# A change to a kernel

A Trainium2 kernel in Tile. Each change is traced through the code before it is run; then its result is given, and at the end why.

## The inputs

From the reference program:

~~~python
D_MODEL = 1024
BATCH = 1
SEQ = 256
DEPTH = 1
RET_HEADS = 4
RET_DK = 256
RET_DV = 512
RET_CHUNK = 128
RET_QK_W = RET_HEADS * RET_DK
RET_V_W = RET_HEADS * RET_DV
ATT_GROUPS = ((128, 1), (512, 4), (2048, 16))
N_ATT_GROUPS = len(ATT_GROUPS)
ATT_HEADS_PER_GROUP = 4
ATT_HEAD_DIM = 128
ATT_GROUP_W = ATT_HEADS_PER_GROUP * ATT_HEAD_DIM
N_ATT_HEADS = N_ATT_GROUPS * ATT_HEADS_PER_GROUP
REL_BUCKETS = 32
REL_MAX_DIST = 2048
D_FF = 4 * D_MODEL
N_BRANCHES = 2
RMS_EPS = 1e-6
GN_EPS = 1e-5
ROPE_BASE = 10000.0
IN_SIZES = ([RET_QK_W, RET_QK_W, RET_V_W, RET_V_W]
            + [ATT_GROUP_W] * (3 * N_ATT_GROUPS)
            + [D_MODEL] * N_BRANCHES)
IN_COLS = sum(IN_SIZES)
IN_OFFSETS = [sum(IN_SIZES[:i + 1]) for i in range(len(IN_SIZES) - 1)]
DEPTH_2 = 2
MLA_HEADS = 8
MLA_NOPE = 64
MLA_ROPE = 32
MLA_V = 64
MLA_Q_RANK = 256
MLA_KV_RANK = 128
Q_BLOCK = 128
POS_MAX_OFFSET = 4096
MLSTM_HEADS = 4
MLSTM_DH = 64
MLSTM_CHUNK = 64
M_INIT = -1e30
TOP_K = 2
def setup_inputs(seed=0):
    out = dict(first_inputs(seed))
    for name, value in second_inputs(seed + 1).items():
        if name != "x":
            out[name + "_2"] = value
    return out
def setup_inputs(seed=0):
    import zlib
    import numpy as np
    out = dict(_drawn_inputs(seed))
    spreads = {}
    factors = {'norm1_g': 3.435,
     'ret_gn_g': 5.767,
     'ret_gn_b': 5.675,
     'norm2_g': 2.747,
     'mla_q_norm_2': 8.0,
     'mla_kv_norm_2': 8.0,
     'mlstm_norm_2': 8.0,
     'ssd_conv_b_2': 8.0,
     'ssd_d_2': 8.0,
     'ssd_norm_2': 6.902,
     'router_group_b_2': 8.0,
     'router_expert_b_2': 7.161}
    for name, (base, spread) in spreads.items():
        noise = np.random.default_rng([zlib.crc32(name.encode()), seed]).standard_normal(out[name].shape)
        drawn = base * np.exp(spread * noise) if base else spread * noise
        out[name] = __import__('jax').numpy.asarray(drawn.astype(out[name].dtype))
    for name, factor in factors.items():
        out[name] = (out[name] * factor).astype(out[name].dtype)
    return out
~~~

## The kernel

This version passes the check below. Parts that the changes do not touch are left out, as marked.

~~~python
import itertools
import math
from contextlib import ExitStack, nullcontext
import numpy as np
import concourse.bass as bass
import concourse.tile as tile
from concourse import mybir
F32 = mybir.dt.float32
F32R = mybir.dt.float32r
I32 = mybir.dt.int32
AF = mybir.ActivationFunctionType
OP = mybir.AluOpType
AX = mybir.AxisListType
PSUM = bass.MemoryType.PSUM
DRAM = bass.MemoryType.DRAM
D = 1024
T = 256
KB = D // 128
# ... lines 19 to 61 left out
def backwards(ap):
    a = [list(e) for e in ap.ap]
# ... lines 64 to 66 left out
class Kern:
    BANKS = {"mm": "X", "acc": "X", "A": "A", "y": "A", "B": "B", "gu": "B"}
    def __init__(self, tc, ctx, I, out):
        self.tc, self.nc, self.I, self.out = tc, tc.nc, I, out
        self.ctx = ctx
        self.cp = ctx.enter_context(tc.tile_pool(name="cp", bufs=1))
        self.ring = ctx.enter_context(tc.tile_pool(name="ring", bufs=3))
        self.xp = ctx.enter_context(tc.tile_pool(name="xp", bufs=2))
        self.sm = ctx.enter_context(tc.tile_pool(name="sm", bufs=4))
# ... lines 76 to 79 left out
        self.gate = self.mark = None
    def psum(self, on=True):
# ... lines 82 to 88 left out
    def ps(self, *shape, tag="sm"):
        tag = next(self.turns) if tag == "sm" else self.BANKS[tag]
        return self.pp.tile(list(shape), F32, name=self.nm("ps"), tag=tag, bufs=4 if tag == "X" else 2)
# ... lines 92 to 94 left out
    def small(self, *shape, tag="s", bufs=None, dt=F32):
        bufs = bufs or (16 if tag in ("s1", "s2", "s4") else 8)
        return self.sm.tile(list(shape), dt, name=self.nm(tag), tag=tag, bufs=bufs)
    def wraw(self, parts, nkb, n, pool=None, tag="raw", bufs=None, tile=None):
# ... lines 99 to 106 left out
    def wsplit(self, raw, pool=None, wtag="w", bufs=None, later=False):
# ... lines 108 to 122 left out
    def wchunks(self, w, k0, k1, cols, free=None, **own):
        n = sum(c[1] for c in cols)
        step = CH // n
        for kb in range(k0, k1, step):
            m = min(step, k1 - kb)
            parts, o = [], 0
            for src, width in cols:
                parts.append((w[kb * 128 : (kb + m) * 128, src : src + width].rearrange("(k p) n -> p k n", p=128), o))
                o += width
            self.gate = self.mark if free is not None and (kb - k0) // step >= free else None
            hi, lo = self.early.pop(0) if self.early else self.wsplit(self.wraw(parts, m, n), **own)
            self.gate = None
            for j in range(m):
                yield kb + j, hi[:, j, :], lo[:, j, :]
# ... lines 137 to 141 left out
    def proj_nat(self, xT, w, cols, k0=0, k1=KB, tag="mm", apart=False, free=None):
# ... lines 143 to 148 left out
        if apart:
            chunks = list(chunks)
# ... lines 151 to 170 left out
    def proj_wide(self, xT, w, kbs, acc, xk0=0, first=True, last=True, hold=0, after=None, behind=False):
        held = []
# ... lines 173 to 175 left out
        for i, kb in enumerate(kbs):
            self.gate = self.mark if behind else None
            h, l = self.wsplit(self.wraw([(w[kb * 128 : kb * 128 + 128, 0:D].unsqueeze(1), 0)], 1, D))
# ... lines 179 to 185 left out
        for t in range(2 if held else 0):
# ... lines 187 to 189 left out
            if after:
                after(t)
    def held_wide(self, xT, w, kbs, acc, xk0=0):
        held = [self.wsplit(self.wraw([(w[kb * 128 : kb * 128 + 128, 0:D].unsqueeze(1), 0)], 1, D)) for kb in kbs]
        def run(t, c, some=range(len(kbs))):
# ... lines 195 to 199 left out
    def opening(self, l):
# ... lines 201 to 205 left out
        def load(i):
            p, k0, k1 = chunks[i]
            parts, o = [], 0
            for src, width in cols[p]:
                parts.append((w2[k0 * 128 : k1 * 128, src : src + width].rearrange("(k p) n -> p k n", p=128), o))
# ... lines 211 to 222 left out
    def rsqrt(self, dst, src, scale, eps):
        w = 1
        for d in src.shape[1:]:
            w *= d
        t = self.small(*src.shape, tag=f"rsq{w}", bufs=3)
        self.nc.gpsimd.tensor_scalar(t, src, scale, eps, op0=OP.mult, op1=OP.add)
        self.nc.gpsimd.tensor_tensor(dst, t, self.mhalf[:, :w] if len(src.shape) == 2 else
                                     self.mhalf[:, :w].rearrange("p (a b) -> p a b", a=src.shape[1]), op=OP.pow)
    def split_to(self, hi, lo, src):
        return self.nc.scalar.activation(hi, src, AF.Copy), self.nc.vector.tensor_sub(lo, src, hi)
    def transposed(self, x, t, xT, tag="sm"):
# ... lines 234 to 239 left out
        if t == 0:
            self.mark = i[1:]
    def new_T(self, name, dt=F32R):
        return [self.xp.tile([128, KB, 256], dt, name=self.nm(name), tag="xt", bufs=2) for _ in range(2)]
    def new_x(self, name):
        return self.xp.tile([128, 2, D], F32, name=self.nm(name), tag="xn", bufs=2)
    def row(self, pool, ap, n, tag, bufs=1, eng=None):
# ... lines 247 to 249 left out
    def setup(self):
        nc, I = self.nc, self.I
# ... lines 252 to 258 left out
        self.rank = self.cp.tile([128, 4], F32, name="rank")
# ... lines 260 to 266 left out
    def setup_rest(self):
# ... lines 268 to 271 left out
        for g in range(4):
            nc.gpsimd.memset(self.rank[:, g : g + 1], 4.0 - g)
            nc.gpsimd.memset(self.gbase[:, g : g + 1], 128.0 * g)
    def load_cols(self, dst, src, n, tag="sm"):
        nc = self.nc
        r = self.ring.tile([128, CH], F32, name=self.nm("raw"), tag="raw", bufs=RAW_BUFS)[:, :128]
        nc.sync.dma_start(r[:n], src)
# ... lines 279 to 281 left out
    def first(self, done, after):
        nc, I, tc = self.nc, self.I, self.tc
        V, S, G, PE, SY = nc.vector, nc.scalar, nc.gpsimd, nc.tensor, nc.sync
# ... lines 285 to 294 left out
        th = self.small(128, 8, tag="s8")
# ... lines 296 to 301 left out
        def ada_acc(cols, n, rows=8):
            wv = w_ada.rearrange("(p k) n -> p k n", k=8)
            acc = phase.tile([128, 512], F32, name=self.nm("ada"), tag="ada", bufs=2)[:, :n]
            step = CH // n
            raws = []
            for k0 in range(0, 8, step):
                parts, o = [], 0
                for src, width in cols:
                    parts.append((wv[:, k0 : k0 + step, src : src + width], o))
                    o += width
                raw = self.wraw(parts, step, n, pool=phase, tag="araw", bufs=ADA_BUFS if phase is pr else 2)
                raws += [raw[:, k] for k in range(step)]
            def sums():
                for k in range(rows):
# ... lines 316 to 319 left out
                    yield
            return acc, sums(), raws
        mod = self.cp.tile([128, 32], F32, name="mod")
        def ada_cols(which, kb, n, rows=8):
            base = which * 3 * D
            acc, sums, raws = ada_acc([(base + kb * 128, n * 128), (base + D + kb * 128, n * 128)], 2 * n * 128, rows)
            def rest():
# ... lines 327 to 337 left out
            return sums, rest
        gd = self.dp.tile([2, D], F32, name="gate_rows")
        def ada_row(which, j):
            base = (2 + 3 * which) * D + j * 512
            b = phase.tile([1, 512], F32, name=self.nm("arow"), tag="rt" if phase is pr else "arow", bufs=1)
            SY.dma_start(b, I["b_ada"][base : base + 512].unsqueeze(0))
# ... lines 344 to 350 left out
        def ada_block(kb):
            sums, rest = ada_cols(1, kb, 2)
            for _ in sums:
                pass
            rest()
# ... lines 356 to 362 left out
        ssq, rstd = self.small(128, 2, tag="s2"), self.small(128, 2, tag="s2")
# ... lines 364 to 373 left out
        def step(g, n=1):
            for _ in range(n):
                next(g, None)
        with tc.manual_schedule():
# ... lines 378 to 386 left out
            sums, rest = ada_cols(0, 0, len(START[0]), 8 - ADA_PE[0])
            step(sums, 8)
# ... lines 389 to 403 left out
            rest()
            def activations(kb, sums):
# ... lines 406 to 408 left out
                step(sums)
# ... lines 410 to 421 left out
            for i, g in enumerate(START):
                if i:
                    old, qk = qk, split_qk(g[0])
                    rest()
# ... lines 426 to 429 left out
                if i + 1 < len(START):
                    n = START[i + 1]
                    sums, rest = ada_cols(0, n[0], len(n), 8 - ADA_PE[i + 1])
# ... lines 433 to 436 left out
                if raws:
                    queries(g[0], *qk, (1,))
                    qk = self.wsplit(raws[0])
                    step(sums)
# ... lines 441 to 444 left out
                step(sums, 8)
# ... lines 446 to 476 left out
        rT, late = None, None
        for h in range(RET_H):
# ... lines 479 to 503 left out
            if late:
                ret_out(*late)
                late = None
# ... lines 507 to 513 left out
            rs = self.small(128, 2, tag="s2")
# ... lines 515 to 520 left out
            for t in range(2):
                V.tensor_scalar(y[:, t], o[t], mv[:, t, 0:1], rs[:, t : t + 1], op0=OP.subtract, op1=OP.mult)
# ... lines 523 to 535 left out
            if h % 2 == 1:
                late = (rT, (h - 1) * 4)
# ... lines 538 to 554 left out
        ret_out(*late)
        pr_.close()
        pt_ = ExitStack()
        pt = pt_.enter_context(tc.tile_pool(name="pt", bufs=2))
        phase = pt
        o_all, mx_all, den_all = [], [], []
        for g in range(ATT_G):
# ... lines 562 to 575 left out
            mx = pt.tile([128, 4, 2], F32, name=self.nm("mx"), tag="mx", bufs=3)
# ... lines 577 to 579 left out
            for h in range(4):
# ... lines 581 to 584 left out
                V.tensor_tensor_reduce(s[:, 0:256], p[:, 0:256], TB[:, h, :], 1.0, -1e30, OP.add, OP.max, mx[:, h, 1:2])
                V.tensor_tensor_reduce(s[:, 256:384], p[:, 256:384], TB[:, h, 128:256], 1.0, -1e30, OP.add, OP.max, mx[:, h, 0:1])
                V.tensor_scalar(nmx[:, h], mx[:, h], -1.0, None, op0=OP.mult)
# ... lines 588 to 601 left out
            mx_all.append(mx)
# ... lines 603 to 619 left out
        M = self.small(128, 4, 2, tag="s8")
        V.tensor_max(M, mx_all[0], mx_all[1])
        V.tensor_max(M, M, mx_all[2])
        W = [self.small(128, 4, 2, tag="s8") for _ in range(3)]
        tot = self.small(128, 4, 2, tag="s8")
        for g in range(3):
# ... lines 626 to 629 left out
            else:
                tt = self.small(128, 4, 2, tag="s8")
# ... lines 632 to 669 left out
        def residual(dst, src, acc, gate, t, c, ms):
# ... lines 671 to 673 left out
            V.tensor_add(dst[:, t, cs], src[:, t, cs], tmp)
# ... lines 675 to 678 left out
        def rms(rstd, ms):
            t = self.small(128, 1, tag="s1")
            G.tensor_scalar(t, ms[:, 0:1], ms[:, 1:2], 1e-6, op0=OP.add, op1=OP.add)
            G.tensor_tensor(rstd, t, self.mhalf[:, 0:1], op=OP.pow)
        def scaling(ms):
            rstd = self.small(128, 1, tag="s1")
# ... lines 685 to 693 left out
        def modulated(t, p):
# ... lines 695 to 700 left out
            for b in range(2):
                self.mark = self.split_to(h2T[0][:, 4 * b : 4 * b + 4, ts], h2T[1][:, 4 * b : 4 * b + 4, ts], tmp[b])
# ... lines 703 to 728 left out
        self.proj_wide(mT, I["w_o"], list(range(KB - hold)), acc, last=False)
        run = self.held_wide(mT, I["w_o"], list(range(KB - hold, KB)), acc)
        ms = [self.small(128, 2, tag="s2") for _ in range(2)]
# ... lines 732 to 775 left out
        def ff2(f, hh):
            self.proj_wide(hh, I["w_ff2"], list(range(f * 4, f * 4 + 4)), acc, xk0=f * 4, first=f == 0, last=False, behind=f == 0)
# ... lines 778 to 782 left out
        run = self.held_wide(prev, I["w_ff2"], list(range(nf * 4 - 4, nf * 4)), acc, nf * 4 - 4)
        ms = [self.small(128, 2, tag="s2") for _ in range(2)]
        rstd = [self.small(128, 1, tag="s1") for _ in range(2)]
# ... lines 786 to 789 left out
        for i in range(2):
            after("weights", i)()
        with tc.manual_schedule():
# ... lines 793 to 802 left out
            done(0, x2)
            run(1, 1, range(2, 4))
            square(x2, 1, 0, ms[1])
            hi = [after("weights", i) for i in (2, 3)]
# ... lines 807 to 810 left out
            for i in range(4):
                after("product", i)
            final(1, 0)
            final(1, 1)
            for i in range(4, 6):
                after("weights", i)()
            done(1, x2)
            for i in range(4, 6):
                after("product", i)
        pm_.close()
        return x2
    def second_setup(self):
        nc, I = self.nc, self.I
        V, S, G, SY = nc.vector, nc.scalar, nc.gpsimd, nc.sync
# ... lines 825 to 837 left out
        ang = self.small(128, 2, 16, tag="s32")
        kk = self.small(128, 2, 16, tag="s32")
# ... lines 840 to 843 left out
        V.tensor_scalar(kk, kk, big, None, op0=OP.subtract)
# ... lines 845 to 862 left out
        self.gs = pc.tile([128, 2, 40], F32, name="gs")
        for l in range(2):
            for i in range(2):
                c = l * 59 + 43 + 8 * i
                V.tensor_mul(self.gw[:, l, :, i * 20 : i * 20 + 20], self.wr[:, l], p2[:, c : c + 8].unsqueeze(2).to_broadcast([128, 8, 20]))
# ... lines 868 to 870 left out
            V.tensor_copy(self.gs[:, l], p)
            V.tensor_add(self.gs[:, l, 20:40], self.gs[:, l, 20:40], self.rows[:, l, 36:56])
# ... lines 873 to 875 left out
        V = self.nc.vector
# ... lines 877 to 883 left out
    def deviation(self, ssq):
        G = self.nc.gpsimd
        rs, u = self.small(128, 1, tag="s1"), self.small(128, 1, tag="s1")
# ... lines 887 to 889 left out
    def sums(self):
        return tuple(self.small(128, 2, tag="s2") for _ in range(3))
    def layer(self, l, x, xT, rounds, track, done, first=None, after=None):
        nc, I, tc = self.nc, self.I, self.tc
        V, S, G, PE, SY = nc.vector, nc.scalar, nc.gpsimd, nc.tensor, nc.sync
# ... lines 895 to 926 left out
        gt = self.small(128, 2, 16, tag="s32")
        v16 = self.small(128, 2, 16, tag="s32")
# ... lines 929 to 946 left out
        e = self.small(128, 2, 16, tag="s32")
        z = self.small(128, 2, 16, tag="s32")
        z2 = self.small(128, 2, 16, tag="s32")
        S.activation(e, v16, AF.Abs)
        S.activation(e, e, AF.Exp, scale=-1.0)
        V.tensor_scalar(z, e, 2.0, None, op0=OP.add)
# ... lines 953 to 958 left out
        V.scalar_tensor_tensor(e, e, 1.0, z, op0=OP.add, op1=OP.mult)
        V.tensor_scalar(e, e, 2.0, None, op0=OP.mult)
        sp = pa.tile([128, 2, 16], F32, name=self.nm("sp"), tag="sp", bufs=1)
        V.scalar_tensor_tensor(sp, v16, 0.0, e, op0=OP.max, op1=OP.add)
        spv = sp.rearrange("p t (d k h) -> p t d k h", d=2, k=2)
        R = self.small(128, 2, 16, tag="s32")
# ... lines 965 to 1022 left out
        wq = [self.wsplit(self.wraw([(I["mla_w_uq"][l][kb * 128 : kb * 128 + 128].unsqueeze(1), 0)], 1, 768)) for kb in range(2)]
        conv(0, a[0])
        conv(1, a[1])
        for t in range(2):
# ... lines 1027 to 1034 left out
            co = self.rope[:, 0, t].unsqueeze(1).to_broadcast([128, 9, 16])
            si = self.rope[:, 1, t].unsqueeze(1).to_broadcast([128, 9, 16])
# ... lines 1037 to 1043 left out
        uh, ul = self.wsplit(self.wraw([(I["mla_w_ukv"][l].unsqueeze(1), 0)], 1, 1024))
# ... lines 1045 to 1059 left out
        for hp in range(4):
# ... lines 1061 to 1066 left out
            V.tensor_copy(kT[64:96], kr[64:96].unsqueeze(1).to_broadcast([32, 2, 256]))
            kTs.append(kT)
        den = pa.tile([128, 2, 8], F32, name=self.nm("den"), tag="den", bufs=1)
        def attend(hp):
# ... lines 1071 to 1078 left out
            for j in range(2):
# ... lines 1080 to 1083 left out
                mx = self.small(128, 2, tag="s2")
                V.tensor_reduce(mx, p, axis=AX.X, op=OP.max)
                V.tensor_scalar(mx, mx, -(96.0 ** -0.5), None, op0=OP.mult)
                P = pa.tile([128, 2, 256], F32, name=self.nm("P"), tag="cv")
                for t in range(2):
                    S.activation(P[:, t], p[:, t], AF.Exp, bias=mx[:, t : t + 1], scale=96.0 ** -0.5, accum_out=den[:, t, h : h + 1])
# ... lines 1090 to 1105 left out
            V.tensor_mul(H[:, :, hp * 128 : hp * 128 + 128].rearrange("p t (h c) -> p t h c", c=64), p,
                         dr.unsqueeze(3).to_broadcast([128, 2, 2, 64]))
        def decay(d, kind, h):
            m = d * 8 + kind * 4 + h
            q = self.ps(128, 256, tag="B")
            PE.matmul(q, self.sel[:, m : m + 1].to_broadcast([48, 128]), us[:, 0 if kind else 1 + d], start=True, stop=True)
# ... lines 1112 to 1116 left out
            V.scalar_tensor_tensor(L[:, 0:256], q, UC[:, full, m : m + 1], mb, op0=OP.subtract, op1=OP.max)
            V.scalar_tensor_tensor(L[:, 256:384], q[:, hs], UC[:, half, m : m + 1], mh, op0=OP.subtract, op1=OP.max)
# ... lines 1119 to 1158 left out
        def space_end(g):
            gc = slice(g * 128, g * 128 + 128)
            ssq = self.small(128, 2, tag="s2")
            rst = self.small(128, 2, tag="s2")
# ... lines 1163 to 1176 left out
        def bulk(i):
            for _ in range(2):
                if i < 4:
                    kb, hw, lw = next(qk_)
# ... lines 1181 to 1184 left out
                else:
                    kb, hw, lw = next(vo_)
# ... lines 1187 to 1217 left out
        def heads_T(b):
# ... lines 1219 to 1221 left out
            if b < 4:
                self.split_to(hT[0][:, b], hT[1][:, b], p[:, 0])
            else:
                gain = p2[:, 35 + b : 36 + b]
                S.activation(hT[0][:, b], p[:, 0], AF.Copy, scale=gain)
                V.scalar_tensor_tensor(hT[1][:, b], p[:, 0], gain, hT[0][:, b], op0=OP.mult, op1=OP.subtract)
        def memory_end(hp):
            NDv = ND[:, :, :, 2 * hp : 2 * hp + 2]
            dd = self.small(128, 2, 2, 2, tag="s8")
            dn = self.small(128, 2, 2, 2, tag="s8")
            V.scalar_tensor_tensor(dd, NDv[:, :, :, :, 64], -1.0, NDv[:, :, :, :, 64], op0=OP.mult, op1=OP.max)
            V.tensor_max(dd, dd, EM[:, :, :, 2 * hp : 2 * hp + 2])
            V.reciprocal(dn, dd)
            hh = pa.tile([128, 2, 2, 2, 64], F32, name=self.nm("hh"), tag="th")
            for t in range(2):
                V.tensor_mul(hh[:, t], NDv[:, t, :, :, 0:64], dn[:, t].unsqueeze(3).to_broadcast([128, 2, 2, 64]))
            hs = pa.tile([128, 2, 2, 64], F32, name=self.nm("hsum"), tag="hs")
            V.tensor_add(hs, hh[:, :, 0], hh[:, :, 1])
            mu = self.small(128, 2, 2, tag="s4")
            va = self.small(128, 2, 2, tag="s4")
            rs = self.small(128, 2, 2, tag="s4")
            wide = lambda a: a.unsqueeze(3).to_broadcast([128, 2, 2, 64])
            V.tensor_reduce(mu, hs, axis=AX.X, op=OP.add)
            V.tensor_scalar(mu, mu, 1.0 / 64, None, op0=OP.mult)
            V.tensor_sub(hs, hs, wide(mu))
            S.activation(hh[:, :, 0], hs, AF.Square)
            V.tensor_reduce(va, hh[:, :, 0], axis=AX.X, op=OP.add)
            self.rsqrt(rs, va, 1.0 / 64, 1e-5)
            V.tensor_mul(hs, hs, wide(rs))
            hc = slice(hp * 128, hp * 128 + 128)
            V.scalar_tensor_tensor(H[:, :, 512 + hp * 128 : 640 + hp * 128], to[:, :, hc], 1.0, hs.rearrange("p t h c -> p t (h c)"),
                                   op0=OP.add, op1=OP.mult)
        w_out = I["w_out"][l]
        acc, wides = [], [int(u[1]) for u in ORDER if u[0] == "W"]
        def wide(b):
            if not acc:
                a = [self.ps(128, 512, tag="mm") for _ in range(4)]
                acc.extend([a[c], a[2 + c]] for c in range(2))
            self.proj_wide(hT, w_out, [b], acc, first=b == wides[0], last=False)
        units = {"A": attend, "B": bulk, "S": space, "M": memory, "E": memory_end, "F": space_end, "T": heads_T, "W": wide}
        for u in ORDER[:-1]:
            units[u[0]](int(u[1]))
        lg = self.small(128, 2, 20, tag="lg", bufs=1)
        xh = self.new_T("xh")
        xh = [a.rearrange("p a b -> p (a b)").rearrange("p (t d) -> p t d", t=2) for a in xh]
        og = self.small(128, 2, 4, tag="og", bufs=1)
        gm = self.small(128, 2, tag="gm", bufs=1)
        place = self.small(128, 2, 2, tag="pl", bufs=1)
        P = self.P = self.lp.tile([128, 2, 512], F32R, name=self.nm("P"), tag="P", bufs=1)
        half = [slice(c * 512, c * 512 + 512) for c in range(2)]
        nms, rs, rTs = [], [], []
        def rows(t, c):
            if c == 0:
                nms.append(self.sums())
                rTs.append(pa.tile([128, KB, 128], F32, name=self.nm("rT"), tag=("v", "ND")[t], bufs=1))
            self.residual2(r, t, c, x, acc[c][t], *nms[t])
            p = self.ps(128, 4, 128, tag="A")
            for j in range(4):
                PE.transpose(p[:, j], r[:, t, (4 * c + j) * 128 : (4 * c + j) * 128 + 128], self.ident)
            return lambda: S.activation(rTs[t][:, 4 * c : 4 * c + 4], p, AF.Copy)
        def logits(t):
            p = self.ps(128, 20, tag="B")
            for kb in range(KB):
                PE.matmul(p, rTs[t][:, kb], self.gw[:, l, kb, 0:20], start=kb == 0, stop=kb == KB - 1)
            return p
        def squares(t, c):
            self.squares(r, t, c, acc[c][t], *nms[t])
        def deviation(t):
            rs.append(self.deviation(nms[t][2]))
        def groups(t, p, out):
            V.scalar_tensor_tensor(lg[:, t], self.gs[:, l, 0:20], nms[t][1][:, 0:1], p, op0=OP.mult, op1=OP.add)
            V.scalar_tensor_tensor(lg[:, t], lg[:, t], rs[t], self.gs[:, l, 20:40], op0=OP.mult, op1=OP.add)
            yield from self.first_max(lg[:, t, 0:4], gm[:, t : t + 1], og[:, t])
            p = self.ps(128, 4, tag="B")
            PE.matmul(p, self.stri, og[:, t], start=True, stop=t == 0)
            if t:
                PE.matmul(p, self.ones, og[:, 0], start=False, stop=True)
            out.append(p)
            V.tensor_tensor_reduce(self.small(128, 4, tag="s8"), self.gbase, og[:, t], 1.0, 0.0, OP.mult, OP.add, place[:, t, 1:2])
        def slots(t, p):
# ... lines 1302 to 1339 stand in the diff
            V.scalar_tensor_tensor(x[:, t, half[c]], x[:, t, half[c]], rs[t], ln1[1][:, c], op0=OP.mult, op1=OP.add)
            S.activation(xh[0][:, t, half[c]], x[:, t, half[c]], AF.Copy)
        def low(t, c):
            V.tensor_sub(xh[1][:, t, half[c]], x[:, t, half[c]], xh[0][:, t, half[c]])
        def step(g, n=1):
            for _ in range(n):
                next(g, None)
        def mixed(a, b, n=1):
            for _ in a:
                step(b, n)
        comb = self.small(128, 2, 16, tag="comb", bufs=1)
        ln1 = [self.row(pa, I[n][l], D, tag, eng=SY).rearrange("p (c n) -> p c n", c=2) for n, tag in (("ln1_g", "qn"), ("ln1_b", "zc"))]
        run = self.held_wide(hT, w_out, LAST, acc)
        self.early = [self.wsplit(self.wraw(*self.gate_up_chunk(l, 0, 2 * j))) for j in range(min(EARLY, HI_BUFS - len(LAST)))]
        with tc.manual_schedule():
            end = [len(LAST) - 1]
            for t in range(1 + SPREAD):
                for c in range(2):
                    run(t, c, range(end[0]))
            units[ORDER[-1][0]](int(ORDER[-1][1]))
            run(0, 0, end)
            run(0, 1, end)
            rest = end if SPREAD else range(len(LAST))
            copy = rows(0, 0)
            run(1, 0, rest)
            copy()
            copy = rows(0, 1)
            run(1, 1, rest)
            copy()
            squares(0, 0)
            squares(0, 1)
            deviation(0)
            gained(0, 0)
            copy = rows(1, 0)
            gained(0, 1)
            p0 = logits(0)
            copy()
            copy = rows(1, 1)
            squares(1, 0)
            copy()
            p1 = logits(1)
# ... lines 1381 to 1387 stand in the diff
            gained(1, 0)
            normal(0, 0)
            for _ in groups(0, p0, at):
                pass
            normal(0, 1)
            s0 = slots(0, at[0])
            mixed(g1, s0)
            step(s0, 20)
            take(0, 0, 0)
# ... lines 1397 to 1403 stand in the diff
            normal(1, 1)
            low(1, 0)
            take(1, 0, 1)
# ... lines 1407 to 1415 stand in the diff
                                  start=t == 0 and kb % 2 == 0, stop=t == 1 and kb % 2 == 1)
    def gate_up_chunk(self, l, i, k0):
        ks = slice(k0 * 128, k0 * 128 + 256)
        return [(self.I[n][l, i, ks].rearrange("(k p) n -> p k n", p=128), o) for n, o in (("w_gate", 0), ("w_up", 256))], 2, 512
    def first_max(self, src, mx, oh, find=True):
        V = self.nc.vector
        r1 = self.small(128, 1, tag="s1")
        if find:
            V.tensor_reduce(mx, src, axis=AX.X, op=OP.max)
            yield
        V.scalar_tensor_tensor(oh, src, mx, self.rank, op0=OP.is_equal, op1=OP.mult)
        yield
        V.tensor_reduce(r1, oh, axis=AX.X, op=OP.max)
        yield
        V.tensor_scalar(oh, oh, r1, None, op0=OP.is_equal)
        yield
    def select(self, P, place, rd, t):
        V = self.nc.vector
        slot = self.small(128, 1, tag="s1")
        V.tensor_scalar(slot, place[:, t, 0:1], 127.5, 1024.0, op0=OP.is_lt if rd else OP.is_gt, op1=OP.mult)
        yield
        V.scalar_tensor_tensor(slot, slot, place[:, t, 1:2], place[:, t, 0:1], op0=OP.add, op1=OP.add)
        yield
        if rd:
            V.tensor_scalar(slot, slot, -128.0 * rd, None, op0=OP.add)
        V.tensor_scalar(P[:, t], self.iota, slot, None, op0=OP.is_equal)
        yield
    def moe(self, l, x, og, comb, place, xh, xp, late, rounds, track, done, after):
        nc, I, tc = self.nc, self.I, self.tc
        V, S, G, PE, SY = nc.vector, nc.scalar, nc.gpsimd, nc.tensor, nc.sync
        p2 = self.p2[:, l * 59 : l * 59 + 59]
        P = self.P
        st_ = ExitStack()
        pa = st_.enter_context(tc.tile_pool(name=f"moe{self.nm('')}", bufs=2))
        xg = [pa.tile([128, KB, 512], F32R, name=self.nm("xg"), tag=f"xg{i}", bufs=1) for i in range(2)]
        def gathered(p, hf, i, j):
            dst = xg[i][:, 2 * j : 2 * j + 2, hf * 256 : hf * 256 + 256]
            if i and j in LO_V:
                self.mark[1] = V.tensor_copy(dst, p)
            else:
                self.mark[0] = S.activation(dst, p, AF.Copy)
        def gather(hf):
            for i in range(2):
                p = [self.ps(128, 2, 256, tag="acc") for _ in range(4)]
                for t in range(2):
                    for c in range(2):
                        self.gather(p, xh, P, hf, t, c, i)
                for j in range(4):
# ... lines 1464 to 1483 stand in the diff
                    for _ in self.select(P, place, rd, t):
                        pass
                gather(0)
            Pf = P.bitcast(F32)
            cs_ = pa.tile([128, 4, 4], F32, name=self.nm("cslot"), tag="cslot", bufs=1)
            PT = pa.tile([128, 4, 256], F32R, name=self.nm("PT"), tag="PT", bufs=1)
            acc, ys = [], {}
            spare, late_ = self.new_x("far").rearrange("p a b -> p (a b)"), []
            count, spare_turn, late_turn = itertools.count(), itertools.cycle(range(2)), itertools.cycle(range(4))
            places = itertools.cycle(["spare"] * 2 + ["far"] * FAR_BUFS + ["late"] * (4 if rounds == 1 else 0) + ["ring"] * RAW_BUFS)
            def load(parts, nkb, n):
                i = next(count)
                if self.early:
                    return self.early.pop(0)
                own = {}
                if i >= FAR:
                    place = next(places)
                    if place == "far" and i >= FAR_LAST:
                        while place == "far":
                            place = next(places)
                    if place == "far":
                        own = dict(pool=pa, tag="far", bufs=FAR_BUFS)
                    elif place == "late":
                        if not late_:
                            late_.extend(a[:, 4 * c : 4 * c + 4].rearrange("p a b -> p (a b)") for a in self.new_T("far", F32) for c in range(2))
                        own = dict(tile=late_[next(late_turn)])
                    elif place == "spare":
                        far = next(spare_turn)
                        own = dict(tile=spare[:, far * CH : far * CH + CH])
                self.gate = ends if i < FREE else None
                w = self.wsplit(self.wraw(parts, nkb, n, **own))
                self.gate = None
                return w
            def shares():
                p = self.ps(128, 4, 4, tag="y")
                for g in range(4):
                    for t in range(2):
                        PE.matmul(p[:, g], Pf[:, t, g * 128 : g * 128 + 128], comb[:, t, g * 4 : g * 4 + 4],
                                  start=g == 0 and t == 0, stop=g == 3 and t == 1)
                V.tensor_copy(cs_, p[:, :, :])
            def gate_up(i, hh):
                hT = None
                g, e = divmod(i, 4)
                gs_ = slice(g * 128, g * 128 + 128)
                pg = self.ps(128, 512, tag="gu")
                for k0 in range(0, KB, 2):
                    hi, lo = load(*self.gate_up_chunk(l, i, k0))
                    for j in range(2):
                        kb = k0 + j
                        self.mm3(pg, (xg[0][:, kb, gs_], xg[1][:, kb, gs_]), (hi[:, j], lo[:, j]), kb == 0, kb == KB - 1)
                    if k0 == 0 and i == 1:
                        shares()
                    if k0 == (2 if i == 1 else 0) and i:
                        hT = turned(hh())
                def gated():
                    th = pa.tile([128, 256], F32, name=self.nm("th"), tag="th")
                    hh = pa.tile([128, 256], F32, name=self.nm("hh"), tag="hh")
                    S.activation(th, pg[:, 0:256], AF.Silu)
                    V.scalar_tensor_tensor(hh, pg[:, 256:512], cs_[:, g, e : e + 1], th, op0=OP.mult, op1=OP.mult)
                    return hh
                if i == 0:
                    return gated, None
                hh = gated()
                return lambda: hh, hT
            def turned(hh):
                p = self.ps(128, 2, 128, tag="gu")
                for j in range(2):
                    PE.transpose(p[:, j], hh[:, j * 128 : j * 128 + 128], self.ident)
                hT = [pa.tile([128, 2, 128], F32R, name=self.nm("ehT"), tag=f"ehT{i}") for i in range(2)]
                self.split_to(hT[0], hT[1], p)
                return hT
            def down_weights(i):
                return [load([(I["w_down"][l, i, j * 128 : j * 128 + 128].unsqueeze(1), 0)], 1, D) for j in range(2)]
            def down(i, hT, w):
                g, e = divmod(i, 4)
                if e == 0:
                    ys[g] = [self.ps(128, 512, tag="y") for _ in range(2)]
                for c in range(2):
                    cs = slice(c * 512, c * 512 + 512)
                    for j in range(2):
# ... lines 1564 to 1585 left out
            def top():
                cnt = self.small(128, 1, tag="s1")
                p = self.ps(128, 4, tag="acc")
                for t in range(2):
                    PE.matmul(p, self.ones, og[:, t], start=t == 0, stop=t == 1)
                V.tensor_reduce(cnt, p, axis=AX.X, op=OP.max)
                V.tensor_max(self.count, self.count, cnt)
            hh = None
            for i in range(16):
# ... lines 1595 to 1600 left out
                if i == SECOND:
                    gather(1)
                    turned_places()
                    if track:
# ... lines 1605 to 1609 left out
            last = rd == rounds - 1
            steps = after if last and after else lambda *_: lambda: None
            sums = [self.sums() for _ in range(2)]
            half = [slice(c * 512, c * 512 + 512) for c in range(2)]
            rs = {}
            def residual(t, c):
                self.residual2(x, t, c, x, acc[c][t], *sums[t])
            def squares(t):
                for c in range(2):
                    self.squares(x, t, c, acc[c][t], *sums[t])
                rs[t] = self.deviation(sums[t][2])
            def gained(t):
                for cs in half:
                    V.scalar_tensor_tensor(x[:, t, cs], x[:, t, cs], sums[t][1][:, 0:1], ln2[0][:, cs], op0=OP.add, op1=OP.mult)
            def normal(t, parts=half):
                for cs in parts:
                    V.scalar_tensor_tensor(x[:, t, cs], x[:, t, cs], rs[t], ln2[1][:, cs], op0=OP.mult, op1=OP.add)
            for i in range(2):
                steps("weights", i)()
            with tc.manual_schedule():
                hT = turned(hh())
                for g in (1, 2):
                    scatter(g, 0)
                down(15, hT, w)
                scatter(3, 0, [0])
                scatter(1, 1)
                scatter(3, 0, [1])
                scatter(2, 1)
                scatter(3, 1)
                if last and l == 1:
                    for c in range(2):
                        residual(0, c)
                    squares(0)
                    residual(1, 0)
                    gained(0)
                    residual(1, 1)
                    squares(1)
                    normal(0)
                    done(0, x)
                    gained(1)
                    for cs in half:
                        normal(1, [cs])
                        done(1, x, cs)
                elif last:
                    for c in range(2):
                        residual(0, c)
                    squares(0)
                    residual(1, 0)
                    gained(0)
                    lo = [steps("weights", i) for i in (2, 3)]
                    normal(0)
                    residual(1, 1)
                    done(0, x)
                    squares(1)
                    for f in lo:
                        f()
                    for i in range(4):
                        steps("product", i)
                    gained(1)
                    normal(1)
                    for i in range(4, 6):
                        steps("weights", i)()
                    done(1, x)
                    for i in range(4, 6):
                        steps("product", i)
            for t in range(0 if last else 2):
                for c in range(2):
                    V.scalar_tensor_tensor(x[:, t, half[c]], acc[c][t], 1.0 / ALPHA, x[:, t, half[c]], op0=OP.mult, op1=OP.add)
        st_.close()
        return x
ALPHA = 4 ** 0.25
CH = 1024
RAW_BUFS = 6
HI_BUFS = 6
ADA_BUFS = 4
ADA_PE = (1, 1, 1, 1, 0)
FAR_BUFS = 7
FAR = 8
FAR_LAST = 48
G1_FREE = 1
FREE = 8
REST = 3
SIDE = (0, 0, 0, 1, 1, 1, 1, 1, 1, 1, 1)
# ... lines 1693 to 1698 stand in the diff
LAST = [4, 5]
def layout(inp):
    a = {k: np.asarray(v) for k, v in inp.items()}
    A = np.ascontiguousarray
    blk = lambda v: v.reshape(-1, 128)
    r = {}
    r["x"] = A(a["x"][0])
    r["c"] = A(a["c"][0])
    for n in ("w_ada", "w_in", "w_ret_out", "w_att_out", "w_o", "w_ff1", "w_ff2", "b_ada"):
        r[n] = A(a[n][0])
    r["rel_bias"] = A(a["rel_bias"])
    r["norm_f_g"] = A(a["norm_f_g"])
    b = a["b_ada"][0].reshape(6, 8, 128)
    r["p1"] = A(np.concatenate([b[0], b[1], b[3], b[4], blk(a["norm1_g"][0]), blk(a["norm2_g"][0]),
                                blk(a["ret_gn_g"][0]), blk(a["ret_gn_b"][0])]))
    rows = []
    for l in range(2):
        rows += [blk(a["mla_q_norm_2"][l]), blk(a["mla_kv_norm_2"][l]), blk(a["ssd_conv_w_2"][l]),
                 blk(a["ssd_conv_b_2"][l]), blk(a["mlstm_norm_2"][l]), blk(a["ssd_norm_2"][l]),
                 blk(a["ln1_g_2"][l]), blk(a["ln1_b_2"][l])]
    r["p2"] = A(np.concatenate(rows))
    r["positions"] = A(a["positions_2"][0])
    for n in ("w_in", "mla_w_uq", "mla_w_ukv", "w_out", "ln1_g", "ln1_b", "ln2_g", "ln2_b"):
        r[n if n in ("mla_w_uq", "mla_w_ukv", "w_out") or n[:2] == "ln" else n + "_2"] = A(a[n + "_2"])
    for n in ("w_gate", "w_up", "w_down"):
        r[n] = A(a[f"expert_{n}_2"])
    r["rows"] = A(np.concatenate([a["mlstm_gate_bias_2"].reshape(2, 16), a["ssd_dt_bias_2"].reshape(2, 8), a["ssd_a_log_2"].reshape(2, 8),
                                  a["ssd_d_2"], a["router_group_b_2"], a["router_expert_b_2"].reshape(2, 16)], 1))
    r["w_router"] = A(np.concatenate([a["router_group_w_2"], a["router_expert_w_2"].transpose(0, 2, 1, 3).reshape(2, D, 16)], 2))
    r.update(host_constants())
    return r
def build(tc, I, out, part=0):
    nc = tc.nc
    with ExitStack() as ctx:
        k = Kern(tc, ctx, I, out)
        tile_ = lambda ap, t: ap[t * 128 : t * 128 + 128]
        put = lambda dst: lambda t, x, cs=slice(0, D): nc.sync.dma_start(tile_(dst, t)[:, cs], x[:, t, cs])
        if part == 1:
            k.first(put(out), lambda *_: lambda: None)
            k.psum(False)
            return
        keep = k.dp.tile([T, D], F32, name="keep")
        nxt = {}
        def turn(tag):
            def f(t, x):
                if t == 0:
                    nxt["xT"] = k.new_T("xT")
                k.transposed(x, t, nxt["xT"], tag=tag)
            return f
        def start(t, x):
            nc.gpsimd.dma_start(tile_(keep, t), x[:, t])
            turn("sm" if t else "mm")(t, x)
        def after(l):
            def f(what, i):
                if ("first", l) not in nxt:
                    nxt["first", l] = k.opening(l)
                    for j in range(3):
                        nxt["first", l][0](j)
                load, split, run, _ = nxt["first", l]
                if what == "product":
                    return run(i, 0, nxt["xT"])
                if i + 3 < 7:
                    load(i + 3)
                return split(i)
            return f
        def again(src):
            x = k.new_x("xin")
            for t in range(2):
                nc.sync.dma_start(x[:, t], tile_(src, t))
            return x
        if part == 2:
            k.psum()
            k.setup()
            k.setup_rest()
            k.load_cols(k.p2, I["p2"], 118)
            k.second_setup()
            x = again(I["x"])
            for t in range(2):
                start(t, x)
        else:
            x = k.first(start, after(0))
# ... lines 1780 to 1782 left out
        def layers(x, rounds, track):
            x = k.layer(0, x, nxt["xT"], rounds, track, turn("y"), nxt.pop(("first", 0), None), after(1) if rounds == 1 else None)
            k.layer(1, x, nxt["xT"], rounds, track, put(out), nxt.pop(("first", 1), None))
# ... lines 1786 to 1797 left out
def kernel(**inputs):
    import concourse.bacc as bacc
    from concourse.bass_utils import run_bass_kernel_spmd
# ... lines 1801 to 1810 left out
~~~

## The check

Each version is built for the chip and then run in the instruction-level simulator with its race detector on. The run must end, and the outputs must be finite and agree with the reference within bounds. A version can fail by a data race, a semaphore race, a deadlock, NaN or inf, wrong values, a read of memory that it has not written, or a refusal by the build. The simulator fills memory that was never written with NaN and refuses most reads of bytes that still belong to an earlier tile. Tile gives a tile its slot at its first write; tiles of one tag take their slots in the order in which the code first writes them, while other ready work may be reordered; a deadlock over slots is found when the kernel is built. The race detector takes semaphore waits and drains, with what follows from them, as order. Queue order serves between TensorE's matmuls and transposes, except in the row-tile case below; on another engine it does not order a compute instruction's write after an earlier compute instruction's read, whatever the distance. It also counts as data races, when nothing orders them, two engines on one PSUM bank and 32-partition quadrant, reads included; two matmuls from different row tiles of one tiling mode into one bank and quadrant; and two Pool instructions in which different Q7 cores both read or both write the same 16 partitions, the cores being counted from each operand's start partition. A wait on an engine's compute instruction covers its earlier compute instructions. Most reads of SBUF or PSUM bytes last written under another tensor's name are refused, padding included.

## Change 1, to the kernel above

~~~diff
--- before.py
+++ after.py
@@ -1302,38 +1302,58 @@
             V.tensor_tensor_reduce(self.small(128, 4, tag="s8"), p, og[:, t], 1.0, 0.0, OP.mult, OP.add, place[:, t, 0:1])
             yield
             yield from self.select(P, place, 0, t)
-        def shares(t):
-            one, four = lambda: self.small(128, 1, tag="s1"), lambda: self.small(128, 4, tag="s8")
-            d, e = (self.small(128, 8, tag="s8") for _ in range(2))
-            el4, el, rest, ce, o1, o2 = self.small(128, 4, 4, tag="s32"), four(), four(), four(), four(), four()
-            m1, m2, gs, q = one(), one(), one(), one()
-            V.tensor_mul(el4, lg[:, t, 4:20].rearrange("p (g e) -> p g e", g=4), og[:, t].unsqueeze(2).to_broadcast([128, 4, 4]))
+        def shares():
+            two, four = lambda: self.small(128, 2, tag="s2"), lambda: self.small(128, 2, 4, tag="s8")
+            over = lambda a: a.unsqueeze(2).to_broadcast([128, 2, 4])
+            rank = self.rank.unsqueeze(1).to_broadcast([128, 2, 4])
+            d, e = (self.small(128, 2, 8, tag="s16", bufs=2) for _ in range(2))
+            el4, el, rest, ce, o1, o2 = self.small(128, 2, 4, 4, tag="s32"), four(), four(), four(), four(), four()
+            m1, m2, gs, q = two(), two(), two(), two()
+            def first_max(src, mx, oh):
+                r = two()
+                V.tensor_tensor(oh, src, over(mx), op=OP.is_equal)
+                yield
+                V.tensor_tensor(oh, oh, rank, op=OP.mult)
+                yield
+                V.tensor_reduce(r, oh, axis=AX.X, op=OP.max)
+                yield
+                V.tensor_tensor(oh, oh, over(r), op=OP.is_equal)
+                yield
+            V.tensor_mul(el4, lg[:, :, 4:20].rearrange("p t (g e) -> p t g e", g=4), og.unsqueeze(3).to_broadcast([128, 2, 4, 4]))
             yield
-            V.tensor_scalar(d[:, 0:4], lg[:, t, 0:4], gm[:, t : t + 1], None, op0=OP.subtract)
+            V.tensor_sub(d[:, :, 0:4], lg[:, :, 0:4], over(gm))
             yield
-            V.tensor_reduce(el, el4.rearrange("p g e -> p e g"), axis=AX.X, op=OP.add)
+            V.tensor_reduce(el, el4.rearrange("p t g e -> p t e g"), axis=AX.X, op=OP.add)
             yield
             V.tensor_reduce(m1, el, axis=AX.X, op=OP.max)
             yield
-            V.tensor_scalar(d[:, 4:8], el, m1, None, op0=OP.subtract)
+            V.tensor_sub(d[:, :, 4:8], el, over(m1))
             yield
             S.activation(e, d, AF.Exp)
-            yield from self.first_max(el, m1, o1, False)
+            yield from first_max(el, m1, o1)
             V.scalar_tensor_tensor(rest, o1, -1e30, el, op0=OP.mult, op1=OP.add)
             yield
-            V.tensor_reduce(gs, e[:, 0:4], axis=AX.X, op=OP.add)
+            V.tensor_reduce(gs, e[:, :, 0:4], axis=AX.X, op=OP.add)
             yield
-            yield from self.first_max(rest, m2, o2)
-            V.tensor_tensor_reduce(four(), o2, e[:, 4:8], 1.0, 0.0, OP.mult, OP.add, m2)
+            V.tensor_reduce(m2, rest, axis=AX.X, op=OP.max)
+            yield
+            yield from first_max(rest, m2, o2)
+            V.tensor_mul(rest, o2, e[:, :, 4:8])
+            yield
+            V.tensor_reduce(m2, rest, axis=AX.X, op=OP.add)
             yield
             V.scalar_tensor_tensor(q, m2, 1.0, gs, op0=OP.add, op1=OP.mult)
             yield
-            V.scalar_tensor_tensor(ce, o2, m2, o1, op0=OP.mult, op1=OP.add)
+            V.tensor_mul(ce, o2, over(m2))
             yield
             V.reciprocal(q, q)
             yield
-            V.scalar_tensor_tensor(comb[:, t].rearrange("p (g e) -> p g e", g=4), og[:, t].unsqueeze(2).to_broadcast([128, 4, 4]), q,
-                                   ce.unsqueeze(1).to_broadcast([128, 4, 4]), op0=OP.mult, op1=OP.mult)
+            V.tensor_add(ce, ce, o1)
+            yield
+            V.tensor_mul(rest, og, over(q))
+            yield
+            V.tensor_mul(comb.rearrange("p t (g e) -> p t g e", g=4), rest.unsqueeze(3).to_broadcast([128, 2, 4, 4]),
+                         ce.unsqueeze(2).to_broadcast([128, 2, 4, 4]))
         def gained(t, c):
             V.scalar_tensor_tensor(x[:, t, half[c]], r[:, t, half[c]], nms[t][1][:, 0:1], ln1[0][:, c], op0=OP.add, op1=OP.mult)
         def normal(t, c):
@@ -1381,7 +1401,7 @@
             squares(1, 1)
             deviation(1)
             at = []
-            sh = [shares(0), shares(1)]
+            sh = shares()
             g1 = groups(1, p1, at)
             xp = [[self.ps(128, 2, 256, tag="acc") for _ in range(4)], [self.ps(128, 2, 256, tag="A") for _ in range(2)]]
             take = lambda t, c, i: self.gather(xp[i], xh, P, 0, t, c, i)
@@ -1397,7 +1417,7 @@
             take(0, 1, 0)
             gained(1, 1)
             normal(1, 0)
-            mixed(slots(1, at[1]), sh[0])
+            mixed(slots(1, at[1]), sh)
             take(1, 0, 0)
             low(0, 0)
             take(0, 0, 1)
@@ -1407,9 +1427,9 @@
             take(1, 1, 0)
             low(0, 1)
             low(1, 1)
-            mixed(sh[0], sh[1])
+            step(sh, HEAD)
         st_.close()
-        return self.moe(l, x, og, comb, place, xh, xp, sh[1], rounds, track, done, after)
+        return self.moe(l, x, og, comb, place, xh, xp, sh, rounds, track, done, after)
     def gather(self, p, xh, P, hf, t, c, i):
         for kb in range(4 * c, 4 * c + 4):
             self.nc.tensor.matmul(p[kb // 2][:, kb % 2], xh[i][:, t, kb * 128 : kb * 128 + 128], P[:, t, hf * 256 : hf * 256 + 256],
@@ -1464,20 +1484,23 @@
                     gathered(p[j], hf, i, j)
         self.mark = [None, None]
         with tc.manual_schedule():
+            def step():
+                for _ in range(LATE):
+                    next(late, None)
             for i in range(2):
                 for j in range(2):
                     gathered(xp[i][j], 0, i, j)
-                    next(late, None)
+                    step()
             xp[1] += [self.ps(128, 2, 256, tag="acc") for _ in range(2)]
             for t in range(2):
                 self.gather(xp[1], xh, P, 0, t, 1, 1)
             for i in range(2):
                 for j in range(2, 4):
                     gathered(xp[i][j], 0, i, j)
-                    next(late, None)
+                    step()
             for _ in late:
                 pass
-        ends = list(self.mark)
+        ends = [m for m in self.mark if m]
         for rd in range(rounds):
             if rd:
                 for t in range(2):
@@ -1693,6 +1716,8 @@
 START = ((0,), (1,), (2, 3), (4, 5), (6, 7))
 EARLY = 1
 SPREAD = 1
+HEAD = 0
+LATE = 1
 SECOND = 0
 LO_V = (0, 2)
 ORDER = "A0 B0 S0 B1 A1 B2 S1 B3 A2 B4 S2 B5 A3 B6 S3 F0 B7 T0 F1 M0 M1 W0 T1 T2 M2 T3 E0 M3 W1 T6 T4 E1 T7 W2 W3 W6 W7 T5".split()
~~~

### Trace

1. Hunks in order.
   - Hunk 1 replaces per-token `shares(t)` by one `shares()` over both tokens. Its temporaries are `s2` [128,2], `s8` [128,2,4], `s32` [128,2,4,4] and a new tag `s16` [128,2,8] with bufs=2. It has a local `first_max`. It reads `lg`, `og`, `gm` and `self.rank`, and writes `comb`.
   - Hunks 2 to 4 make `sh` a single generator, stepped by `slots(1, ...)`, then by `step(sh, HEAD)`, then handed to `moe`.
   - Hunk 5 wraps `next(late, None)` in `step()` run `LATE` times, and makes `ends` skip empty marks.
   - Hunk 6 adds `HEAD = 0` and `LATE = 1`.
   - No PSUM tile, DMA or explicit semaphore is altered.

2. Are both halves of the inputs written before `shares()` reads them? The old generator for t=0 needed only token 0; the new first operation reads `lg[:, :, 4:20]` and `og` whole. `groups(0, p0, at)` is run to its end, and `mixed(g1, s0)` runs `for _ in a`, so `g1 = groups(1, p1, at)` is exhausted too. These write `lg[:, t]` (20 columns), `gm[:, t : t + 1]` and `og[:, t]` for both t. `sh` is a generator, so its body starts only at its first `next`, in `mixed(slots(1, at[1]), sh)`, which stands later. All the bytes exist by then, under the same names.

3. Trip counts. `slots(1)` yields once after its reduce and three times in `select` with rd 0, so 4 steps of `sh` run: `el4`, `d[:, :, 0:4]`, `el`, `m1`. `step(sh, 0)` runs nothing. `shares` has 5 yields, then 4, then 3 (`rest`, `gs`, `m2`), then 4, then 7, which is 23, and a last multiply after the last yield. In `moe` the two double loops take 4 + 4 steps, reaching 12 yields, and `for _ in late: pass` drains the other 11 and the multiply into `comb`. So `comb` is complete before `moe`'s own `shares()` issues the matmul that reads it; that is an ordinary tracked read after write.

4. Does anything outlive its pool? `st_.close()` comes before `moe` continues `sh`. The temporaries come from `self.small`, hence `self.sm`; `lg`, `og`, `gm` and `comb` do too, and `self.rank` is in `self.cp`. Nothing in `shares` uses `pa` or `ln1`, so closing the layer's pool frees none of its bytes.

5. Shapes and engine rules. `el4` is [128,2,4,4]; `lg[:, :, 4:20]` rearranged has row step 20; `og.unsqueeze(3)` broadcasts with step 0. That is three free dimensions per operand. The Trainium skill's page on DVE scalar operands describes a tensor-tensor layout of three 3-D patterns, and the code already issues `V.tensor_mul(hh[:, t], NDv[:, t, :, :, 0:64], ...)` with [2,2,64] operands. The reduce of `"p t g e -> p t e g"` gives [2,4] from [2,4,4], the same rank as the reduce into `va`. The final multiply writes `comb` as [2,4,4] from two broadcast views and fits likewise. Every operand is fp32 in SBUF, starting at partition 0, so the rules on PSUM inputs and differing quadrants do not arise.

6. Are all bytes written before they are read? `d` holds 2×8 values; columns 0:4 come from `lg - gm` and 4:8 from `el - m1`, each over both tokens, ahead of `S.activation(e, d, AF.Exp)`. `e` is written whole by it. `rest` is written by the `-1e30` operation before its maximum, then reused for `o2*e` and later for `og*q`. `m2` is first the maximum, which `first_max` consumes, then the sum. Each reuse has its earlier readers ahead of it in program order, and Tile tracks the write after read.

7. Are the values the same? Local `first_max` gives (src==mx)·rank, then the row maximum r, then equality with r. Ranks are 4,3,2,1, so the first of several maxima wins, per token because `over(r)` broadcasts [128,2] over the innermost 4. This equals `self.first_max`. The second weight is the sum of `o2*e`, as the fused reduce gave. Then q = 1/((m2+1)·gs), ce = o2·m2 + o1, and comb = (og·q)·ce. At most rounding could differ from the old form. The maximum of `rest` is taken explicitly, replacing `find=True`; no step was lost.

8. Could slots deadlock? `s2` has 16 slots: the two `sums()` triples hold 6, and `m1`, `m2`, `gs`, `q` and two `r` add 6, for 12. `s8` has 8: `el`, `rest`, `ce`, `o1`, `o2` make 5, with room beside the scratch of `slots` and `groups`, which dies at once. `s32` needs one of 8. `s16` needs exactly `d` and `e`, with 2 slots; layer 1's pair waits only for layer 0's pair, whose readers finished in `moe`. No tile waits for a later instruction.

9. Is `s16` used elsewhere with another depth? No printed line names it; left-out lines cannot settle that. Its growth is 2 × 64 B per partition, and a full space sum cannot be formed.

10. Order in the manual block. At the fifth step DVE subtracts into `d`; at the sixth ACT computes `e`. ACT's copies `gathered(xp[0][...])` wait on matmuls issued earlier, and the DVE copies for `LO_V` stand among the steps. Each wait points back in program order. `xp[1] += ...` takes two `X` banks after `xp[0][0]` and `xp[0][1]` have been copied out, as the unchanged order gives, so no circle forms.

11. `ends = [m for m in self.mark if m]`. With `LO_V = (0, 2)`, i=1 and j=0 or 2 set `mark[1]`, and all other copies set `mark[0]`; both are set, so the list keeps both instructions. The inner `step` in `moe` hides no printed name there, since `steps` is separate, and the layer's own `step(g, n)` accepts `HEAD` of 0.

12. Removed code: the per-token generators and `mixed(sh[0], sh[1])`. The moved DVE work touches no PSUM. The riskiest new access is the two-token read of `lg`, `og` and `gm`, closed by `mixed(g1, s0)` running `g1` out. Next is the depth-2 `s16` tag, which holds exactly two tiles. No fault was found; the forecast is a pass, with a small reserve for the unseen uses of `s16`.

Verdict before the run: it passes the check (chance of passing: 90 in 100).

### Result

The version passed the check.

## Why change 1 passed

A near version deadlocked:

~~~text
DeadlockException: Deadlock detected!
Tile raw_1495_8563 (needed by I-8564, InstDMACopy from kernel.py::105) is waiting for a slot of tag 'raw' of pool 'ring' (bufs=6); all of that tag's slots are held by raw_1454_8393, raw_1457_8406, raw_1460_8419, raw_1480_8503, raw_1484_8526, raw_1492_8550.
Tile s16_1431_8291 (needed by I-8344, InstActivation from kernel.py::1332) is waiting for a slot of tag 's16' of pool 'sm' (bufs=1); all of that tag's slots are held by s16_1430_8290.
[cut]
~~~

From that version to this one:

~~~diff
--- before.py
+++ after.py
@@ -1307,5 +1307,5 @@
             over = lambda a: a.unsqueeze(2).to_broadcast([128, 2, 4])
             rank = self.rank.unsqueeze(1).to_broadcast([128, 2, 4])
-            d, e = (self.small(128, 2, 8, tag="s16", bufs=1) for _ in range(2))
+            d, e = (self.small(128, 2, 8, tag="s16", bufs=2) for _ in range(2))
             el4, el, rest, ce, o1, o2 = self.small(128, 2, 4, 4, tag="s32"), four(), four(), four(), four(), four()
             m1, m2, gs, q = two(), two(), two(), two()
~~~

The place most open to breaking is the new pair `d, e` under tag `s16`, kept right by `bufs=2`. `d` is written by two `V.tensor_sub` calls, and its only reader is `S.activation(e, d, AF.Exp)`. That same instruction is the first write of `e`. So `e` must take a slot while `d` still holds one, and the tag needs two slots.

The near version had `bufs=1`. Its message says `s16_1431_8291`, needed by `I-8344`, an `InstActivation`, waits for a slot held by `s16_1430_8290`. By creation order these are `d` (1430) and `e` (1431). The slot of `d` frees only after the instruction that waits for it, which is a circle of one. The `raw` entry in the message is likely work stalled behind it; the message does not say so.

The deciding rule comes from the statement of the check: a tile gets its slot at its first write. The message confirms it. No program came of the near build, so nothing reached a chip.

With two slots the pair fits. The pair of layer 1 waits only for the pair of layer 0, whose reads are drained by `for _ in late: pass`. The two-token reads of `lg`, `og` and `gm` stand after `mixed(g1, s0)`, which runs `g1` to its end.

The trace in hindsight. The forecast was right. Step 8 decided it: "`s16` needs exactly `d` and `e`, with 2 slots", which is what the near version's message turns on. Step 12 ranked the two-token read first and `s16` second; the near run shows `s16` to be the exact fit.

Recounted: 23 yields (5 + 4 + 3 + 4 + 7), 4 steps before `moe`, 8 inside its loops, 11 yields left; 12 `s2` tiles of 16 slots, 5 `s8` tiles of 8, and 64 B for each `s16` tile.

Step 9 left open other uses of `s16` in left-out lines. The pass shows that nothing there stops this build. The near message names only `s16_1430_8290` as holder.

To carry over. When a change adds a pool tag for several small tiles, find any instruction that reads one tile of the tag and makes the first write of another: both must hold slots at once, so `bufs` must cover them together.
